# A change to a kernel

A Trainium2 kernel in raw Bass. Each change is traced through the code before it is run; then its result is given, and at the end why.

## The inputs

From the reference program:

~~~python
D_MODEL = 1024
BATCH = 1
SEQ = 128
DEPTH = 2
DEC_BATCH = 1
DEC_SEQ = 1024
PAST_LEN = 128
GRID_W = 64
N_RET_LAYERS = (DEPTH + 1) // 2
N_ATT_LAYERS = DEPTH // 2
HY_W = D_MODEL // 2
HY_EMB = 33
HY_BANDS = (HY_EMB - 1) // 2
HY_FF = 64
HY_TARGET = 1e-2
HY_FAST = 0.3
HY_SLOW = 1.5
RET_W = D_MODEL // 2
RET_HEADS = 4
RET_HEAD_DIM = RET_W // RET_HEADS
RET_CHUNK = 128
DIFF_HEADS = 8
DIFF_HEAD_DIM = D_MODEL // (2 * DIFF_HEADS)
Q_BLOCK = 128
ROPE_BASE = 10000.0
N_EXPERTS = 16
EC_FACTOR = 2
EXPERT_FF = 1024
EVEN_IN = 3 * HY_W + 4 * RET_W
EPS = 1e-6
kernel_name = "hyena_retnet_diffattn_ec_diffusion_step"
~~~

The reference program's inputs, by name, type and shape:

~~~text
x_prompt: float32 [1, 128, 1024]
x_sample: float32 [1, 1024, 1024]
state_ret: float32 [1, 1, 2, 4, 128, 128]
cache_k: float32 [1, 1, 128, 8, 128]
cache_v: float32 [1, 1, 128, 8, 128]
c: float32 [1, 1024]
c_ctx: float32 [1024]
w_mod: float32 [2, 1024, 6144]
b_mod: float32 [2, 6144]
norm1_g: float32 [2, 1024]
norm2_g: float32 [2, 1024]
w_in_even: float32 [1, 1024, 3584]
hy_short_w: float32 [1, 3, 1536]
hy_short_b: float32 [1, 1536]
hy_f1_w: float32 [1, 33, 64]
hy_f1_b: float32 [1, 64]
hy_freq1: float32 [1, 64]
hy_f2_w: float32 [1, 64, 64]
hy_f2_b: float32 [1, 64]
hy_freq2: float32 [1, 64]
hy_f3_w: float32 [1, 64, 2048]
hy_bias: float32 [1, 2, 512]
ret_decay: float32 [1, 2, 4]
w_out_even: float32 [1, 1024, 1024]
w_in_odd: float32 [1, 1024, 3072]
lam_q1: float32 [1, 64]
lam_k1: float32 [1, 64]
lam_q2: float32 [1, 64]
lam_k2: float32 [1, 64]
subln_g: float32 [1, 128]
w_out_odd: float32 [1, 1024, 1024]
moe_router: float32 [2, 1024, 16]
moe_wg: float32 [2, 16, 1024, 1024]
moe_wu: float32 [2, 16, 1024, 1024]
moe_wd: float32 [2, 16, 1024, 1024]
final_g: float32 [1024]
~~~

## The kernel

This version passes the check below. Parts that the changes do not touch are left out, as marked.

~~~python
from contextlib import ExitStack
import math
import numpy as np
import concourse.bass as bass
from concourse import mybir
ALU = mybir.AluOpType
ACT = mybir.ActivationFunctionType
AX = mybir.AxisListType
F32 = mybir.dt.float32
I32 = mybir.dt.int32
U32 = mybir.dt.uint32
P = 128
D = 1024
DK = D // P
LAT, CTX = 1024, 128
NT = LAT + CTX
T = NT // P
HW = 512
RH = 4
AH = 8
NE = 16
CAPL, CAPC = 2 * LAT // NE, 2 * CTX // NE
CAP = CAPL + CAPC
EPS = 1e-6
NS = 4
U = 4096
# ... lines 27 to 29 left out
def tables():
    def order(L):
        return np.concatenate([np.arange(0, L, 2), np.arange(1, L, 2)])
# ... lines 33 to 42 stand in the diff
    t["ctx_dft"] = np.stack([np.cos(a), np.sin(a), np.cos(a).T / CTX, np.sin(a).T / CTX], 1)
    feats, wins = [], []
    for L in (LAT, CTX):
        pos = np.arange(L, dtype=np.float32)
        tt = pos / np.float32(L - 1)
        ww = np.float32(2.0 * math.pi) * pos / np.float32(L)
# ... lines 49 to 72 left out
    t["iota"] = np.broadcast_to(i[None, :], (P, P))
    fr = (10000.0 ** (-np.arange(16, dtype=np.float32) / np.float32(16))).astype(np.float32)
    tok = np.arange(LAT)
    d = np.arange(P) % 64
    where = np.where((d // 32)[:, None] == 0, (tok // 64)[None, :], (tok % 64)[None, :]).astype(np.float32)
# ... lines 78 to 89 stand in the diff
        def sb(name, shape, dt=F32):
            return ctx.enter_context(nc.sbuf_tensor(name, shape, dt))
# ... lines 92 to 95 left out
        adds = {"n.ssq": T, "n.var": 3, "n.std": 3, "n.xn": T, "n.tA": T, "n.tD": T, "n.evA": T, "n.evD": T,
# ... lines 97 to 103 left out
                "e.gu": 8 * NE, "e.sg": 8 * NE, "e.hid": 8 * NE, "e.d": 8 * NE, "e.dn": 8 * NE,
                "e.to": NE, "e.rows": NE, "e.added": 16 * NE, "e.scattered": NE}
        carried = {"e.cast": ("e.pe_ctx", 0), "e.cb": ("e.pe_ctx", 1), "e.cx": ("e.pe_ctx", 5), "e.c0": ("e.pe_ctx", 10),
# ... lines 107 to 114 stand in the diff
            pre, k = shared.get(head + ".", (head + ".", 0))
            name = pre + tail if _ else name
            base, off = carried.get(name, (name, 0))
            return base, off + (k * adds[base] if k else 0), name
        def s(name):
            name = common(name)[0]
            if name not in made:
                made[name] = ctx.enter_context(nc.semaphore(name))
            return made[name]
        ahead = {"e.dn": 1, "e.to": 1, "e.rows": 1, "e.hid": 1, "e.scattered": 1}
        def at(name, value):
            base, off, name = common(name)
            return s(base), value + off + ahead.get(name, 0)
        ring = sb("ring", [P, NS, U])
        hT = sb("hT", [P, DK * NT])
        yT = sb("yT", [P, DK * NT])
        big = sb("big", [P, 2 * T * D])
# ... lines 132 to 134 left out
        colB = sb("colB", [P, 80])
# ... lines 136 to 141 left out
        cdft = sb("cdft", [P, 4, P])
# ... lines 143 to 149 left out
        ones = gstf[:, 0:P]
        gmv = gstf[:, 0:72].rearrange("p (j c) -> p j c", c=2)
        ps = ctx.enter_context(nc.psum_tensor("ps", [P, 8, 512], F32))
# ... lines 153 to 157 left out
        ud = nc.dram_tensor("hy_u", [12, P, NT], F32, kind="Internal").ap()
        kd = nc.dram_tensor("hy_spec", [2, 2, P, U], F32, kind="Internal").ap()
# ... lines 160 to 162 left out
        def unit(src, ready=None):
            units.append((src, ready))
            return len(units) - 1
        def w_units(w, cols):
            return [unit(w[:, c:c + 512].rearrange("(k p) n -> p k n", p=P)) for c in cols]
        mod_units = w_units(a["w_mod"][0], range(0, 6144, 512)) + w_units(a["w_mod"][1], range(0, 6144, 512))
# ... lines 169 to 177 stand in the diff
            w = a[("moe_wg", "moe_wu", "moe_wg", "moe_wu", "moe_wd", "moe_wd")[j]]
            c = (0, 0, 512, 512, 0, 512)[j]
# ... lines 180 to 187 left out
        def slot(n):
            return ring[:, n % NS, :]
        def landed(eng, n, more=0):
            eng.wait_ge(*at(f"slot{n % NS}_landed", 16 * (n // NS + 1) + more))
        def free(ins, n):
            ins.then_inc(s(f"slot{n % NS}_free"), 1)
        hTv = hT[:, :].rearrange("p (k t) -> p k t", k=DK)
        yTv = yT[:, :].rearrange("p (k t) -> p k t", k=DK)
# ... lines 196 to 209 left out
        fstage = big[:, 0:4096].rearrange("p (b f c) -> p b f c", b=2, f=4)
        fstagec = big[:, 4096:5120].rearrange("p (f c) -> p f c", f=2)
        ftmp = big[:, 5120:7168].rearrange("p (f c) -> p f c", f=4)
# ... lines 213 to 229 left out
        sm = [yT[:, i * 512:(i + 1) * 512] for i in range(2)]
        qfb = [yT[:, i:i + 1024].rearrange("p (d n) -> p d n", d=2) for i in (1024, 3072)]
# ... lines 232 to 244 stand in the diff
        va = big[:, 9216:18432].rearrange("p (t d) -> p t d", t=T)
        qTa = yTv
        cosT = misc[:, 0:1024]
        sinT = misc[:, 1024:2048]
        eb = hT[:, 0:4608].rearrange("p (b m k) -> p b m k", b=2, m=2)
# ... lines 250 to 252 left out
        ckT = hT[:, 7936:8960].rearrange("p (h t) -> p h t", h=AH)
# ... lines 254 to 262 left out
        sg = [big[:, 7552 + i * CAP:7552 + (i + 1) * CAP] for i in range(2)]
# ... lines 264 to 328 left out
        class Chain:
            def __init__(self, eng, name):
                self.eng, self.sem, self.n = eng, s(name), 0
            def raised(self, ins):
                ins.then_inc(self.sem, 1)
                self.n += 1
            def __call__(self, ins):
                self.raised(ins)
                self.eng.wait_ge(self.sem, self.n)
# ... lines 338 to 341 left out
        def _(sp):
            def first(dst, src, name):
                sp.dma_start(dst, src).then_inc(s(name), 16)
            def load(n):
                src, ready = units[n]
# ... lines 347 to 350 left out
                if n == swap_unit:
                    sp.sem_inc(s(f"slot{n % NS}_landed"), 16)
                    return
                dst = slot(n) if len(src.shape) == 2 else slot(n).rearrange("p (k n) -> p k n", k=src.shape[1])
                sp.dma_start(dst, src).then_inc(s(f"slot{n % NS}_landed"), 16)
            def experts(l):
                base = exp_units[l]
                def pair(i, last):
                    for ee in range(2):
                        for j in range(6):
                            n = base + 6 * ee + j
                            sp.wait_ge(*at(f"slot{n % NS}_free", n // NS + 3 * i))
                            sp.dma_start(slot(n).rearrange("p (k n) -> p k n", k=DK),
                                         expert_src(l, 2 * i + ee, j).rearrange("(k p) n -> p k n", p=P)
                                         ).then_inc(s(f"slot{n % NS}_landed"), 16)
# ... lines 366 to 396 left out
        def _(pool):
            def ld(dst, src, name):
                pool.dma_start(dst, src).then_inc(s(name), 16)
            pool.sem_inc(s("e.scattered"), ahead["e.scattered"])
            ld(small[:, :], tab["small"], "c.small")
            ld(cdft[:, :, :], tab["ctx_dft"], "c.small")
            pool.wait_ge(*at("c.rows", 16 * 9))
# ... lines 404 to 409 stand in the diff
                    ld(X[:, t, :], src, f"x{t}.landed")
            for o in range(2):
                if o == 1:
                    pool.wait_ge(*at("f.fold", 2))
# ... lines 414 to 422 stand in the diff
                    load_x(a["x_sample"][0], a["x_prompt"][0], (6, 5, 0, 1, 2, 3))
                pool.wait_ge(*at("f.specc_out", 16 * (o + 1)))
            load_x(a["x_sample"][0], a["x_prompt"][0], (4,))
            ld(rtab, tab["decay"], "r.tab")
            ld(dk[:, 0:1, :], a["ret_decay"].rearrange("o d h -> o (d h)").partition_broadcast(P), "r.tab")
            for i, name in enumerate(("lam_q1", "lam_k1", "lam_q2", "lam_k2")):
                ld(lamv[:, i:i + 1, :], a[name].partition_broadcast(P), "r.tab")
            for j in range(12):
                pool.wait_ge(*at("p.u", j + 1))
                pool.dma_start(ud[j], ubuf[j % 2]).then_inc(s(f"p.u_out{j % 2}"), 16)
# ... lines 433 to 436 left out
            for d, dst in ((0, sfwd), (1, sbwd[:, 7, :])):
                ld(dst.rearrange("p (h n) -> p h n", h=RH),
                   a["state_ret"][0, 0, d].rearrange("h p n -> p h n"), "r.s0")
            pool.wait_ge(*at("r.st", 9))
            for d in range(2):
# ... lines 442 to 452 stand in the diff
                    load_x(a["x_sample"][0], a["x_prompt"][0])
                else:
# ... lines 455 to 475 left out
            def experts(l):
                m = f"e{l}."
                pool.wait_ge(*at(m + "affT", 2))
                pool.dma_start(aftd, affT[:, 0:LAT]).then_inc(s(m + "aft_out"), 16)
# ... lines 480 to 482 left out
                def broadcast(e):
                    pool.dma_start(bc[e % 2].rearrange("p (o t) -> p o t", o=1),
                                   aftd[e:e + 1, :].partition_broadcast(P)).then_inc(s(m + f"bc{e % 2}"), 16)
                def gather(b):
                    pool.sem_inc(s("e.pool_turn"), 1)
# ... lines 488 to 493 left out
                for e in range(NE):
# ... lines 495 to 501 left out
                    pool.sem_inc(s("e.pool_turn"), 1)
# ... lines 503 to 540 left out
            for t in range(T):
                pool.wait_ge(*at("z.y", t + 1))
                dst = out[1][0, t * P:(t + 1) * P, :] if t < 8 else out[0][0]
# ... lines 544 to 547 left out
        def _(pe):
# ... lines 549 to 557 left out
            def sine_layer(n):
                if n:
                    pe.wait_ge(*at("f.sin", n))
                w, src = ((f1w, featT), (f2w, harg))[n]
# ... lines 562 to 584 left out
            for kind, o, j in start_plan:
# ... lines 586 to 607 left out
                else:
# ... lines 609 to 613 left out
                    kt, f = j // 2, j % 2
# ... lines 615 to 653 left out
            def retention():
# ... lines 655 to 660 left out
                pe.wait_ge(*at("r.ktev", T))
                def state(k, c):
# ... lines 663 to 668 left out
                    i.then_inc(s("r.stmm"), 1)
# ... lines 670 to 673 left out
                def scores(c):
# ... lines 675 to 679 left out
                    i.then_inc(s("r.sc"), 1)
                scores(0)
                for c in range(T):
# ... lines 683 to 694 left out
                    if c >= 2:
                        pe.wait_ge(*at("r.oev", c - 1))
# ... lines 697 to 704 left out
                for t in range(T):
                    pe.wait_ge(*at("r.on", t + 1))
                    if t >= 2:
                        pe.wait_ge(*at("r.otev", t - 1))
                    for h in range(RH):
                        i = tr(ps[:, 6 + t % 2, h * P:(h + 1) * P], vtok[:, t, h * P:(h + 1) * P], ident[:, :])
                    i.then_inc(s("r.ot"), 1)
# ... lines 712 to 790 stand in the diff
                for g in range(2):
                    for half in range(2):
                        for c in range(4):
                            i = mm(ps[:, 4 + 2 * g + half, c * P:(c + 1) * P],
                                   modc[:, l, 16 + 4 * half + c, g:g + 1].to_broadcast([P, P]), ident[:, :],
# ... lines 796 to 809 left out
                for n in us:
                    pe.sem_inc(s(f"slot{n % NS}_free"), 1)
                pe.wait_ge(*at(p + "x", 2 * T))
                pe.wait_ge(*at(p + "gev", 4))
            def experts(l):
                m = f"e{l}."
                base = exp_units[l]
                pe.wait_ge(*at(m + "tab", 64))
# ... lines 818 to 955 left out
            def attention():
# ... lines 957 to 986 left out
                def turn(src, before, nt, first=True, ninth=True, oev=None):
                    if first:
                        pe.wait_ge(*at("a.tev", before))
                        for t in range(min(nt, 8)):
                            if t == 4 and oev:
                                pe.wait_ge(*at("a.oev", oev))
                            i = tr(ps[:, 6 + t // 4, (t % 4) * P:(t % 4 + 1) * P], src(t), ident[:, :])
                            if t % 4 == 3 or t == nt - 1:
                                i.then_inc(s("a.t"), 1)
                    if ninth and nt == 9:
                        pe.wait_ge(*at("a.tev", before + 1))
                        tr(ps[:, 6, 0:P], src(8), ident[:, :]).then_inc(s("a.t"), 1)
# ... lines 999 to 1049 left out
        def _(act):
# ... lines 1051 to 1072 left out
            def norm(p, l, n, x_ready, groups=by_three):
# ... lines 1074 to 1082 left out
                for k, tiles in enumerate(groups):
# ... lines 1084 to 1089 left out
                    A(stat[:, 2, tiles[0]:tiles[0] + 3], stat[:, 1, tiles[0]:tiles[0] + 3], ACT.Sqrt
                      ).then_inc(s(p + "std"), 1)
# ... lines 1092 to 1104 left out
            def project_even():
                for j in range(len(even_jobs)):
# ... lines 1107 to 1111 left out
                    if j < 8:
                        dst = (qT if j < 4 else kT)[:, j % 4, :].rearrange("p (g t) -> p g t", g=3)
# ... lines 1114 to 1124 left out
            def retention():
                for t in range(T):
                    act.wait_ge(*at("r.kt", t + 1))
                    A(ktok[:, t, :], ps[:, 6 + t % 2, :], ACT.Copy).then_inc(s("r.ktev"), 1)
                for c in range(T):
                    act.wait_ge(*at("r.o", c + 1))
                    act.wait_ge(*at("r.vd", min(9 + c + 1, 16)))
                    A(vtok[:, c, :], ps[:, 4 + c % 2, :], ACT.Copy).then_inc(s("r.oev"), 1)
                act.wait_ge(*at("r.var", 1))
                A(gstf[:, 108:144], gstf[:, 108:144], ACT.Sqrt).then_inc(s("r.std"), 1)
                for t in range(T):
                    act.wait_ge(*at("r.ot", t + 1))
# ... lines 1137 to 1153 stand in the diff
                    for half in range(2):
                        A(grow[:, g, half * 512:(half + 1) * 512], ps[:, 4 + 2 * g + half, :], ACT.Copy
                          ).then_inc(s(f"o{l}.gev"), 1)
            def experts(l):
                m = f"e{l}."
                base = exp_units[l]
                for j in range(3):
                    act.wait_ge(*at(m + "lg", j + 1))
                    A(lpart[:, 384 * j:384 * (j + 1)], ps[:, j, 0:384], ACT.Copy).then_inc(s(m + "lpart"), 1)
                act.wait_ge(*at(m + "sub", 1))
                A(affm, affm, ACT.Exp).then_inc(s(m + "exp"), 1)
                for g in range(3):
                    act.wait_ge(*at(m + "at", g + 1))
                    w = 512 if g < 2 else P
                    A(affT[:, 512 * g:512 * g + w], ps[0:NE, 1 + g, 0:w], ACT.Copy).then_inc(s(m + "affT"), 1)
# ... lines 1169 to 1172 left out
                def found_out(e):
                    act.wait_ge(*at(m + "fr", e + 1))
                    A(found_rows, ps[:, 7, 0:P], ACT.Copy).then_inc(s(m + "frev"), 1)
                def context_in(g, ks, bk, n_done):
                    e0, n = ctx_groups[g]
                    w = n * CAPC
                    act.wait_ge(*at(m + "cx", n_done + 1))
# ... lines 1180 to 1185 left out
                for e in range(NE):
                    for f in range(8):
# ... lines 1188 to 1197 left out
                        A(sg[f % 2], ps[:, 3 + f % 2, 0:CAP], ACT.Silu).then_inc(s(m + "sg"), 1)
                        if e == 1 and f < 4:
                            context_in(1, (2 * f, 2 * f + 1), 2, 1 + f)
                    if e == NE - 1:
                        act.wait_ge(*at(m + "c0", 1))
                        A(gcT, ps[:, 7, 0:2 * P].rearrange("p (g n) -> p g n", g=2), ACT.Copy).then_inc(s(m + "c0ev"), 1)
# ... lines 1204 to 1217 left out
            def project_odd():
                act.wait_ge(*at("x8.stored", 16))
                for j in range(len(odd_jobs)):
# ... lines 1221 to 1224 left out
                    if j < 16:
                        dst = (qTa if j < 8 else kTa)[:, j % 8, :].rearrange("p (g t) -> p g t", g=3)
# ... lines 1227 to 1295 left out
        def _(dve):
            ts, tt, stt = nc.vector.tensor_scalar, nc.vector.tensor_tensor, nc.vector.scalar_tensor_tensor
            cp, rec, ms = nc.vector.tensor_copy, nc.vector.reciprocal, nc.vector.memset
            ch = Chain(dve, "dve.chain")
            dve.sem_inc(s("e.rows"), ahead["e.rows"])
            dve.sem_inc(s("e.hid"), ahead["e.hid"])
            ms(ones, 1.0).then_inc(s("f.ones"), 1)
# ... lines 1303 to 1305 left out
            cp(colB[:, 0:73], ps[:, 1, 0:73]).then_inc(s("c.cols"), 1)
            dve.wait_ge(*at("f.in", 16 * 8))
            def sine_layer(i):
                dve.wait_ge(*at("f.h12", i + 1))
                src = ps[0:64, 3 * i:3 * i + 3, 0:384]
# ... lines 1311 to 1317 left out
            def add_taps(o, j):
                dve.wait_ge(*at("f.abs", 18 * o + j + 1))
                g = int(j >= 16)
                tt(facc[:, g, :], habs[j % 2], facc[:, g, :], ALU.add).then_inc(s("f.acc"), 1)
                dve.wait_ge(*at("f.acc", 18 * o + j + 1))
# ... lines 1323 to 1331 left out
            for kind, o, j in start_plan:
# ... lines 1333 to 1337 left out
                elif kind == "tap":
                    if j == 0:
# ... lines 1340 to 1346 stand in the diff
                    if j:
                        add_taps(o, j - 1)
                    if j > 3 and j % 2 == 0:
                        sum_taps(j // 2 - 1)
                elif kind == "sum":
# ... lines 1352 to 1355 left out
                    dve.wait_ge(*at("f.sum", o + 1))
                    ch(ts(facc, ps[:, 4:6, :], EPS, None, ALU.add))
                    rec(facc, facc).then_inc(s("f.fold"), 1)
                    dve.wait_ge(*at("f.fold", o + 1))
                else:
# ... lines 1361 to 1377 stand in the diff
                    dve.wait_ge(*at("f.spec", 9 * o + j + 1))
            mod_columns(len(mod_units) - 1)
# ... lines 1380 to 1385 left out
            def rstd(p, k, tiles):
# ... lines 1387 to 1389 left out
                dve.wait_ge(*at(p + "std", k + 1))
# ... lines 1391 to 1411 left out
            def decays():
                dve.wait_ge(*at("r.tab", 16 * 6))
# ... lines 1414 to 1417 left out
                stt(dk[:, 1, :], dk[:, 0, :], -1.0, dk[:, 0, :], ALU.mult, ALU.max).then_inc(s("r.d"), 1)
# ... lines 1419 to 1429 left out
                for d in range(2):
                    ts(kdec[:, d, :], dk[:, 0, 4 * d:4 * d + 4], small[:, d:d + 1], None, ALU.mult)
                    for h in range(RH):
                        lg = dk[:, 0, 4 * d + h:4 * d + h + 1]
                        dst = (rmask if d == 0 else rarg)[:, h * P:(h + 1) * P]
# ... lines 1435 to 1459 left out
            def retention():
# ... lines 1461 to 1485 left out
                def weigh(c):
                    dve.wait_ge(*at("r.sc", c + 1))
# ... lines 1488 to 1497 left out
                def moments(t):
                    dve.wait_ge(*at("r.oev", t + 1))
# ... lines 1500 to 1506 left out
                for c in range(T):
                    if c + 1 < T:
                        weigh(c + 1)
                    if c < 7:
                        k = 9 + c
                        dve.wait_ge(*at("r.stmm", k + 1))
# ... lines 1513 to 1524 left out
                dve.wait_ge(*at("r.std", 1))
                ch(rec(gstf[:, 72:108], gstf[:, 108:144]))
                for t in range(T):
                    for h in range(RH):
                        j = 4 * t + h
                        v = vtok[:, t, h * P:(h + 1) * P]
                        i = ts(v, v, gmv[:, j, 0:1], gstf[:, 72 + j:73 + j], ALU.subtract, ALU.mult)
                    ch(i)
                    tt(vtok[:, t, :], vtok[:, t, :], gtok[:, t, :], ALU.mult).then_inc(s("r.on"), 1)
# ... lines 1534 to 1587 stand in the diff
                for t in range(T):
                    g = int(t == 8)
                    dve.wait_ge(*at(f"x{t}.landed", 16 * (2 + 2 * l if t < 8 else 2 + l)))
                    for half in range(2):
                        hs = slice(512 * half, 512 * half + 512)
                        dve.wait_ge(*at(p + "mm", 2 * t + half + 1))
# ... lines 1594 to 1597 left out
            def experts(l):
                m = f"e{l}."
                dve.wait_ge(*at(m + "tab", 64))
# ... lines 1601 to 1606 left out
                tt(affm, lg, wide(rowmax[:, 0, :]), ALU.subtract).then_inc(s(m + "sub"), 1)
# ... lines 1608 to 1617 left out
                def rank_tile(row, b, t):
                    mine = tg[:, b, t, 1:2]
                    t0 = P * t
# ... lines 1621 to 1792 left out
def kernel(**inputs):
# ... lines 1794 to 1796 left out
    arrays, a, tab = {}, {}, {}
# ... lines 1798 to 1800 left out
    for name, v in tables().items():
        arrays["tab_" + name] = v
        tab[name] = nc.dram_tensor("tab_" + name, v.shape, F32, kind="ExternalInput").ap()
# ... lines 1804 to 1807 left out
~~~

## The check

Each version is built for the chip and then run in the instruction-level simulator with its race detector on. The run must end, and the outputs must be finite and agree with the reference within bounds. A version can fail by a data race, a semaphore race, a deadlock, NaN or inf, wrong values, a read of memory that it has not written, or a refusal by the build. The simulator fills memory that was never written with NaN and refuses most reads of bytes that still belong to an earlier tile. The race detector takes semaphore waits and drains, with what follows from them, as order. Queue order serves between TensorE's matmuls and transposes, except in the row-tile case below; on another engine it does not order a compute instruction's write after an earlier compute instruction's read, whatever the distance. It also counts as data races, when nothing orders them, two engines on one PSUM bank and 32-partition quadrant, reads included; two matmuls from different row tiles of one tiling mode into one bank and quadrant; and two Pool instructions in which different Q7 cores both read or both write the same 16 partitions, the cores being counted from each operand's start partition. A wait on an engine's compute instruction covers its earlier compute instructions. Most reads of SBUF or PSUM bytes last written under another tensor's name are refused, padding included.

## Change 1, to the kernel above

~~~diff
--- before.py
+++ after.py
@@ -33,10 +33,16 @@
     t = {}
     n = order(LAT).astype(np.float64)
     w = 2 * np.pi * (np.arange(512) + 0.5) / (2 * LAT)
-    for name, f in (("cos", np.cos), ("sin", np.sin)):
-        m = f(n[:, None] * w[None, :])
+    bins = np.concatenate([np.arange(256), 511 - np.arange(256)])
+    side = np.where(np.arange(512) < 256, 1.0, -1.0)
+    for name, f, sg in (("cos", np.cos, np.ones(512)), ("sin", np.sin, side)):
+        m = f(n[:, None] * w[None, bins]) * sg[None, :]
         t["fwd_" + name] = m.reshape(8, P, 512).transpose(1, 0, 2)
-        t["inv_" + name] = (m.T / LAT).reshape(4, P, LAT).transpose(1, 0, 2)
+    n4 = (4 * np.arange(256)[None, :] + np.arange(4)[:, None]).reshape(-1).astype(np.float64)
+    a4 = n4[:, None] * w[None, 0:256]
+    c4 = np.stack([np.cos(a4), np.sin(a4)])
+    t["fwd4"] = c4.reshape(2, 8, P, 256).transpose(2, 0, 1, 3).reshape(P, U)
+    t["inv4"] = (c4.transpose(0, 2, 1) / LAT).reshape(2, 2, P, LAT).transpose(2, 0, 1, 3).reshape(P, U)
     nc_ = np.arange(CTX, dtype=np.float64)
     wc = 2 * np.pi * (np.arange(CTX) + 0.5) / (2 * CTX)
     a = nc_[:, None] * wc[None, :]
@@ -78,12 +84,6 @@
     ang = where * fr[d % 16][:, None]
     sign = np.where((d % 32) < 16, -1.0, 1.0)[:, None]
     t["rope"] = np.stack([np.cos(ang), np.sin(ang) * sign], 1)
-    for h in range(2):
-        t[f"fwd{h}"] = np.stack([np.reshape(t["fwd_" + f], (P, 8, 512))[:, :, 256 * h:256 * h + 256]
-                                 for f in ("cos", "sin")], 1).reshape(P, U)
-        t[f"inv{h}"] = np.stack([np.reshape(t["inv_" + f], (P, 4, 1024))[:, 2 * h:2 * h + 2]
-                                 for f in ("cos", "sin")], 1).reshape(P, U)
-    del t["inv_cos"], t["inv_sin"]
     return {k: np.ascontiguousarray(v.astype(np.float32)) for k, v in t.items()}
 def build(nc, a, out, tab):
     with ExitStack() as ctx:
@@ -107,8 +107,9 @@
                    "e.c1": ("e.pe_ctx", 11), "e.cm": ("e.pe_ctx", 13),
                    "e.cbev": ("e.act_ctx", 0), "e.cxev": ("e.act_ctx", 4), "e.c0ev": ("e.act_ctx", 9),
                    "e.c1ev": ("e.act_ctx", 12), "e.coh": ("e.dve_ctx", 0), "e.xctx": ("e.dve_ctx", 2),
-                   "a.kt": ("r.kt", T), "a.s": ("r.stmm", 16), "a.t": ("r.sc", T), "a.pv": ("h.x", 10),
-                   "a.ckT": ("r.ktev", T), "a.tev": ("r.oev", T), "a.e": ("h.vtev", 2 * T), "a.std": ("r.std", 1),
+                   "a.kt": ("r.kt", T), "a.s": ("r.stmm", 16), "a.t": ("r.sc", T), "a.pv": ("h.x", 8),
+                   "a.ckT": ("r.ktev", T), "a.tev": ("r.oev", T), "a.e": ("h.vtev", 4 * T), "h.xt": ("f.h3", 36), "h.cx": ("f.abs", 36), "h.cs": ("f.acc", 36),
+                   "h.Y": ("f.taps", 36), "h.uw": ("f.dftmm", 18), "h.yc": ("f.sum", 2), "a.std": ("r.std", 1),
                    "a.nm": ("r.sm", T), "a.a": ("r.qf", 8), "a.oev": ("r.on", T), "a.var": ("r.var", 1)}
         def common(name):
             head, _, tail = name.partition(".")
@@ -169,9 +170,9 @@
         even_units = w_units(a["w_in_even"][0], [1536, 2048, 2560, 3072, 0, 512, 1024])
         hy_units = []
         for o in range(2):
-            hy_units.append([unit(tab["fwd0"]), unit(tab["fwd1"]),
-                             unit(kd[o, 0], ("f.spec_out", 16 * 4 * (o + 1))), unit(kd[o, 1], None),
-                             unit(tab["inv0"]), unit(tab["inv1"])])
+            hy_units.append([unit(tab["fwd4"]),
+                             unit(kd[o, 0], ("f.spec_out", 32 * 4 * (o + 1))), unit(kd[o, 1], None),
+                             unit(tab["inv4"])])
         oute_units = w_units(a["w_out_even"][0], [0, 512])
         exp_units = {}
         def expert_src(l, e, j):
@@ -232,13 +233,15 @@
         vdec = yT[:, 2048:3072].rearrange("p (d n) -> p d n", d=2)
         sctx = yT[:, 3072:4096].rearrange("p (d n) -> p d n", d=2)
         bnb = yT[:, 4096:4312].rearrange("p (j c) -> p j c", c=6)
-        zT = [big[:, i * 4608:(i + 1) * 4608].rearrange("p (c t) -> p c t", c=4) for i in range(3)]
-        vt = big[:, 13824:18432].rearrange("p (t c) -> p t c", t=T)
-        spec = hT[:, 0:8192].rearrange("p (k f c) -> p k f c", k=4, f=4)
-        specc = hT[:, 8192:9216].rearrange("p (f c) -> p f c", f=2)
-        xh = yT[:, 0:2048].rearrange("p (f c) -> p f c", f=4)
-        xq = yT[:, 2048:4096].rearrange("p (f c) -> p f c", f=4)
-        ht = yT[:, 4096:4608]
+        zT = [big[:, i * 4608:(i + 1) * 4608].rearrange("p (c t) -> p c t", c=4) for i in range(2)]
+        vt = big[:, 13824:18432].rearrange("p (b t c) -> p b t c", b=2, t=T)
+        yb = [big[:, 9216 + 2048 * i:11264 + 2048 * i] for i in range(2)]
+        xe = yT[:, 2304:4352].rearrange("p (e f c) -> p e f c", e=4, f=2)
+        ctmp = yT[:, 4352:4608]
+        spec = [hT[:, 2048 * i:2048 * i + 2048].rearrange("p (r f c) -> p r f c", r=4, f=2) for i in range(3)]
+        wb = hT[:, 6144:8192].rearrange("p (e f c) -> p e f c", e=4, f=2)
+        specc = hT[:, 8192:9216].rearrange("p (b f c) -> p b f c", b=2, f=2)
+        hbrow = yT[:, 5760:6784].rearrange("p (l n) -> p l n", l=1)
         kctx = misc[:, :].rearrange("p (o f c) -> p o f c", o=2, f=2)
         grow = misc[:, :].rearrange("p (g d) -> p g d", g=2)
         kTa = big[:, 0:9216].rearrange("p (h t) -> p h t", h=AH)
@@ -404,6 +407,8 @@
             pool.wait_ge(*at("f.in", 16 * 8))
             ld(fwd_c, tab["fwd_cos"], "f.dft")
             ld(fwd_s, tab["fwd_sin"], "f.dft")
+            pool.wait_ge(*at("f.sin", 2))
+            ld(hbrow, a["hy_bias"].rearrange("l o c -> l (o c)").partition_broadcast(P), "f.hb")
             def load_x(src_l, src_c, tiles=range(T)):
                 for t in tiles:
                     src = src_l[t * P:(t + 1) * P, :] if t < 8 else src_c
@@ -414,9 +419,11 @@
                     load_x(a["x_sample"][0], a["x_prompt"][0], (8, 7))
                 for kt in range(4):
                     pool.wait_ge(*at("f.spec", 9 * o + 2 * kt + 2))
-                    pool.dma_start(kd[o, kt // 2, :, (kt % 2) * 2048:(kt % 2 + 1) * 2048],
-                                   fstage[:, kt % 2].rearrange("p f c -> p (f c)")).then_inc(s("f.spec_out"), 16)
-                    pool.wait_ge(*at("f.spec_out", 16 * (4 * o + kt + 1)))
+                    at_ = 2048 * (kt % 2) + 1024 * (kt // 2)
+                    for b in range(2):
+                        pool.dma_start(kd[o, b, :, at_:at_ + 1024].rearrange("p (f c) -> p f c", f=4),
+                                       fstage[:, kt % 2, :, 256 * b:256 * b + 256]).then_inc(s("f.spec_out"), 16)
+                    pool.wait_ge(*at("f.spec_out", 32 * (4 * o + kt + 1)))
                 pool.wait_ge(*at("f.spec", 9 * (o + 1)))
                 pool.dma_start(kcd[:, o, :, :], fstagec).then_inc(s("f.specc_out"), 16)
                 if o == 1:
@@ -442,11 +449,33 @@
                 pool.dma_start(out[2][0, 0, d].rearrange("h p n -> p h n"),
                                sctx[:, d, :].rearrange("p (h n) -> p h n", h=RH)).then_inc(s("r.sctx_out"), 16)
             pool.wait_ge(*at("r.o", T))
-            for i in range(3):
-                if i == 2:
-                    pool.wait_ge(*at("r.otev", T))
+            for i in range(2):
                 ld(zT[i], ud[4 * i:4 * i + 4].rearrange("c p t -> p c t"), f"h.u{i}")
             ld(kctx, kcd, "h.kctx")
+            def hyena():
+                ch = Chain(pool, "pool.chain")
+                tt = nc.gpsimd.tensor_tensor
+                for i in range(8):
+                    y = yb[i % 2].rearrange("p (g e f c) -> p g e f c", g=2, e=2, f=2)
+                    g = spec[i % 3]
+                    pool.wait_ge(*at("h.Y", i + 1))
+                    tt(wb[:, 0:2], y[:, :, 0], y[:, :, 1], ALU.add)
+                    tt(wb[:, 2:4], y[:, :, 0], y[:, :, 1], ALU.subtract).then_inc(s("h.uw"), 1)
+                    pool.wait_ge(*at("h.uw", i + 1))
+                    if i >= 3:
+                        pool.wait_ge(*at("h.y", 2 * ((i - 3) // 2) + 2))
+                    tt(g[:, 0], wb[:, 0], wb[:, 1], ALU.add)
+                    tt(g[:, 2], wb[:, 0], wb[:, 1], ALU.subtract)
+                    tt(g[:, 1, 0], wb[:, 2, 0], wb[:, 3, 1], ALU.subtract)
+                    tt(g[:, 1, 1], wb[:, 2, 1], wb[:, 3, 0], ALU.add)
+                    tt(g[:, 3, 0], wb[:, 2, 0], wb[:, 3, 1], ALU.add)
+                    tt(g[:, 3, 1], wb[:, 2, 1], wb[:, 3, 0], ALU.subtract).then_inc(s("h.spec"), 1)
+                    pool.wait_ge(*at("h.spec", i + 1))
+                    if i in (3, 5):
+                        b = (i - 3) // 2
+                        pool.wait_ge(*at("h.z", 2 * b + 2))
+                        ld(zT[1][:, 2 * b:2 * b + 2, :], ud[8 + 2 * b:10 + 2 * b].rearrange("c p t -> p c t"), f"h.u{2 + b}")
+            hyena()
             def after_mixer(l):
                 pool.wait_ge(*at(f"m{l}.big_free", 1))
                 if l == 0:
@@ -712,79 +741,83 @@
                 pe.wait_ge(*at("r.otev", T))
                 pe.wait_ge(*at("r.oev", T))
             def hyena():
-                for o in range(2):
-                    fwd0, fwd1, _, _, inv0, inv1 = hy_units[o]
+                def turn(p):
+                    o, b = p // 2, p % 2
                     if o == 0:
                         pe.wait_ge(*at("h.u0", 16))
                     else:
-                        pe.wait_ge(*at("h.z", 4))
+                        pe.wait_ge(*at("h.z", 2 * (p - 2) + 2))
+                    if p:
+                        pe.wait_ge(*at("h.cs", p))
+                    if p >= 2:
+                        pe.wait_ge(*at("h.x", 2 * (p - 2) + 2))
                     for m in range(T):
                         if m >= 2:
-                            pe.wait_ge(*at("h.vtev", T * o + m - 1))
-                        for c in range(4):
+                            pe.wait_ge(*at("h.vtev", T * p + m - 1))
+                        for c in range(2):
                             if m < 8:
-                                t0 = 2 * (m % 4) * P + m // 4
-                                src = zT[0][:, c, t0:t0 + 2 * P - 1:2]
+                                t0 = 512 * (m % 2) + m // 2
+                                src = zT[0][:, 2 * b + c, t0:t0 + 4 * P - 3:4]
                             else:
-                                src = zT[0][:, c, LAT:NT]
+                                src = zT[0][:, 2 * b + c, LAT:NT]
                             i = tr(ps[:, 6 + m % 2, c * P:(c + 1) * P], src, ident[:, :])
                         i.then_inc(s("h.vt"), 1)
-                    pe.wait_ge(*at("h.vtev", T * (o + 1)))
-                    fwd = [slot(n).rearrange("p (f t k) -> p f t k", f=2, t=8) for n in (fwd0, fwd1)]
-                    inv = [slot(n).rearrange("p (f k t) -> p f k t", f=2, k=2) for n in (inv0, inv1)]
-                    for j, kt in enumerate((4, 0, 1, 2, 3)):
-                        b = 4 * (j % 2)
-                        if j >= 2:
-                            pe.wait_ge(*at("h.xh", 5 * o + j - 1))
-                        if kt == 4:
+                    pe.wait_ge(*at("h.vtev", T * (p + 1)))
+                    for f in range(2):
+                        i = mm(ps[:, 7, 256 * f:256 * f + 256], cdft[:, f, :], vt[:, b, 8, :], start=True, stop=True)
+                    i.then_inc(s("h.cx"), 1)
+                def forward(p, kt):
+                    o, b = p // 2, p % 2
+                    i = 2 * p + kt
+                    landed(pe, hy_units[o][0])
+                    w = slot(hy_units[o][0]).rearrange("p (f t k) -> p f t k", f=2, t=8)[:, :, :, kt * P:(kt + 1) * P]
+                    if i:
+                        pe.wait_ge(*at("h.xt", i))
+                    for r in range(4):
+                        for f in range(2):
+                            for h in range(2):
+                                ins = mm(ps[:, r, 256 * f:256 * f + 256], w[:, f, 2 * r + h, :], vt[:, b, 2 * r + h, :],
+                                         start=h == 0, stop=h == 1)
+                    ins.then_inc(s("h.x"), 1)
+                def back_context(p):
+                    pe.wait_ge(*at("h.cs", p + 1))
+                    for c in range(2):
+                        cs = slice(c * P, (c + 1) * P)
+                        mm(ps[:, 6, cs], specc[:, p % 2, 0, cs], cdft[:, 2, :], start=True, stop=False)
+                        i = mm(ps[:, 6, cs], specc[:, p % 2, 1, cs], cdft[:, 3, :], start=False, stop=True)
+                    i.then_inc(s("h.yc"), 1)
+                def back(p, c):
+                    landed(pe, hy_units[p // 2][3])
+                    w = slot(hy_units[p // 2][3]).rearrange("p (f k t) -> p f k t", f=2, k=2)
+                    cs = slice(c * P, (c + 1) * P)
+                    if 2 * p + c:
+                        pe.wait_ge(*at("h.z", 2 * p + c))
+                    for kt in range(2):
+                        pe.wait_ge(*at("h.spec", 2 * p + kt + 1))
+                        g = spec[(2 * p + kt) % 3]
+                        for r in range(4):
                             for f in range(2):
-                                i = mm(ps[:, f, :], cdft[:, f, :], vt[:, 8, :], start=True, stop=True)
-                        else:
-                            if kt % 2 == 0:
-                                landed(pe, (fwd0, fwd1)[kt // 2])
-                            for f in range(4):
-                                for n in range(4):
-                                    tt_, ks = 4 * (f % 2) + n, slice((kt % 2) * P, (kt % 2 + 1) * P)
-                                    i = mm(ps[:, b + f, :], fwd[kt // 2][:, f // 2, tt_, ks], vt[:, tt_, :],
-                                           start=n == 0, stop=n == 3)
-                        i.then_inc(s("h.x"), 1)
-                        if kt == 1:
-                            pe.wait_ge(*at("h.x", 5 * o + 3))
-                            pe.sem_inc(s(f"slot{fwd0 % NS}_free"), 1)
-                    pe.wait_ge(*at("h.x", 5 * (o + 1)))
-                    pe.sem_inc(s(f"slot{fwd1 % NS}_free"), 1)
-                    def back(c, kts):
-                        b = 4 + 2 * (c % 2)
-                        cs = slice(c * P, (c + 1) * P)
-                        for par in range(2):
-                            for kt in kts:
-                                for f in range(2):
-                                    mm(ps[:, b + par, :], spec[:, kt, 2 * par + f, cs],
-                                       inv[kt // 2][:, f, kt % 2, par * 512:(par + 1) * 512],
-                                       start=kt == 0 and f == 0, stop=kt == 3 and f == 1)
-                    def back_context(c):
-                        cs = slice(c * P, (c + 1) * P)
-                        mm(ps[:, c % 2, 0:P], specc[:, 0, cs], cdft[:, 2, :], start=True, stop=False)
-                        mm(ps[:, c % 2, 0:P], specc[:, 1, cs], cdft[:, 3, :], start=False, stop=True
-                           ).then_inc(s("h.y"), 1)
-                    pe.wait_ge(*at("h.xh", 5 * o + 4))
-                    pe.wait_ge(*at("h.spec", 5 * o + 3))
-                    landed(pe, inv0)
-                    back(0, range(2))
-                    back(1, range(2))
-                    pe.wait_ge(*at("h.spec", 5 * o + 4))
-                    landed(pe, inv1)
-                    back(0, (2,))
-                    back(1, (2,))
-                    pe.wait_ge(*at("h.spec", 5 * (o + 1)))
-                    for c in range(4):
-                        if c >= 2:
-                            pe.wait_ge(*at("h.z", 4 * o + c - 1))
-                        back(c, range(4) if c >= 2 else (3,))
-                        back_context(c)
-                    pe.wait_ge(*at("h.y", 4 * (o + 1)))
-                    pe.sem_inc(s(f"slot{inv0 % NS}_free"), 1)
-                    pe.sem_inc(s(f"slot{inv1 % NS}_free"), 1)
+                                i = mm(ps[:, 4 + r // 2, 256 * (r % 2):256 * (r % 2) + 256], g[:, r, f, cs],
+                                       w[:, f, kt, 256 * r:256 * r + 256], start=kt == 0 and f == 0, stop=kt == 1 and f == 1)
+                    i.then_inc(s("h.y"), 1)
+                turn(0)
+                forward(0, 0)
+                forward(0, 1)
+                for p in range(4):
+                    if p < 3:
+                        turn(p + 1)
+                        forward(p + 1, 0)
+                    back_context(p)
+                    back(p, 0)
+                    if p < 3:
+                        forward(p + 1, 1)
+                        if p % 2 == 0:
+                            pe.wait_ge(*at("h.x", 2 * p + 4))
+                            pe.sem_inc(s(f"slot{hy_units[p // 2][0] % NS}_free"), 1)
+                    back(p, 1)
+                    if p % 2:
+                        pe.wait_ge(*at("h.y", 2 * p + 2))
+                        pe.sem_inc(s(f"slot{hy_units[p // 2][3] % NS}_free"), 1)
                 pe.wait_ge(*at("h.z", 8))
             def out_project(l, us):
                 p = f"o{l}."
@@ -1137,17 +1170,10 @@
                     A(yTv[:, 4:8, t * P:(t + 1) * P], ps[:, 6 + t % 2, :].rearrange("p (h n) -> p h n", h=RH),
                       ACT.Copy).then_inc(s("r.otev"), 1)
             def hyena():
-                for o in range(2):
+                for p in range(4):
                     for m in range(T):
-                        act.wait_ge(*at("h.vt", T * o + m + 1))
-                        A(vt[:, m, :], ps[:, 6 + m % 2, :], ACT.Copy).then_inc(s("h.vtev"), 1)
-                    for j in range(5):
-                        act.wait_ge(*at("h.x", 5 * o + j + 1))
-                        if 5 * o + j:
-                            act.wait_ge(*at("h.spec", 5 * o + j))
-                        b = 4 * (j % 2)
-                        nf = 4 if j else 2
-                        A(xh[:, 0:nf, :], ps[:, b:b + nf, :], ACT.Copy).then_inc(s("h.xh"), 1)
+                        act.wait_ge(*at("h.vt", T * p + m + 1))
+                        A(vt[:, p % 2, m, :], ps[:, 6 + m % 2, 0:2 * P], ACT.Copy).then_inc(s("h.vtev"), 1)
             def gate_rows(l):
                 act.wait_ge(*at(f"o{l}.g", 1))
                 for g in range(2):
@@ -1340,7 +1366,7 @@
                         dve.wait_ge(*at("f.win", 16))
                         ch(ms(facc, 0.0))
                         if o:
-                            dve.wait_ge(*at("f.spec_out", 64))
+                            dve.wait_ge(*at("f.spec_out", 128))
                             dve.wait_ge(*at("f.specc_out", 16))
                     dve.wait_ge(*at("f.h3", 18 * o + j + 1))
                     tt(FH[:, j // 2, j % 2, :], ps[:, j % 4, :], win[:, j // 2, :], ALU.mult).then_inc(s("f.taps"), 1)
@@ -1361,17 +1387,22 @@
                     dve.wait_ge(*at("f.dftmm", 9 * o + j + 1))
                     kt, f = j // 2, j % 2
                     b = 2 * (j % 3)
+                    hb = hbrow[:, 0, o * HW:(o + 1) * HW]
                     if j == 8:
                         for h in range(2):
                             i = tt(fstagec[:, h, :], ps[:, b + h, :], facc[:, 1, :], ALU.mult)
-                        i.then_inc(s("f.spec"), 1)
+                        ch(i)
+                        tt(fstagec[:, 0, :], fstagec[:, 0, :], hb, ALU.add).then_inc(s("f.spec"), 1)
                         dve.wait_ge(*at("f.spec", 9 * o + 9))
                         continue
                     for h in range(2):
                         i = tt(ftmp[:, h, :], ps[:, b + h, :], facc[:, 0, :], ALU.mult)
                     ch(i)
+                    if f == 0:
+                        dve.wait_ge(*at("f.hb", 16))
+                        ch(tt(ftmp[:, 0, :], ftmp[:, 0, :], hb, ALU.add))
                     if kt >= 2 and f == 0:
-                        dve.wait_ge(*at("f.spec_out", 16 * (4 * o + kt - 1)))
+                        dve.wait_ge(*at("f.spec_out", 32 * (4 * o + kt - 1)))
                     st = fstage[:, kt % 2]
                     tt(st[:, f, :], ftmp[:, 0, :], ftmp[:, 1, :], ALU.add)
                     tt(st[:, 2 + f, :], ftmp[:, 0, :], ftmp[:, 1, :], ALU.subtract).then_inc(s("f.spec"), 1)
@@ -1534,54 +1565,80 @@
             def hyena():
                 dve.wait_ge(*at("h.kctx", 16))
                 dve.wait_ge(*at("r.sctx_out", 32))
-                for o in range(2):
-                    xq3 = xq.rearrange("p (q f) c -> p q f c", q=2)
-                    A2 = xh[:, 0:2, :]
-                    B2 = xh[:, 2:4, :]
-                    dve.wait_ge(*at("h.xh", 5 * o + 1))
-                    kr, ks = kctx[:, o, 0, :], kctx[:, o, 1, :]
-                    tt(xq[:, 0, :], xh[:, 0, :], kr, ALU.mult)
-                    tt(xq[:, 1, :], xh[:, 1, :], ks, ALU.mult)
-                    tt(xq[:, 2, :], xh[:, 0, :], ks, ALU.mult)
-                    ch(tt(xq[:, 3, :], xh[:, 1, :], kr, ALU.mult))
-                    if o:
-                        dve.wait_ge(*at("h.y", 4))
-                    tt(specc[:, 0, :], xq[:, 0, :], xq[:, 1, :], ALU.subtract)
-                    tt(specc[:, 1, :], xq[:, 2, :], xq[:, 3, :], ALU.add).then_inc(s("h.spec"), 1)
-                    dve.wait_ge(*at("h.spec", 5 * o + 1))
-                    for kt in range(4):
-                        n = hy_units[o][2 + kt // 2]
-                        dve.wait_ge(*at("h.xh", 5 * o + kt + 2))
-                        xf = xh.rearrange("p (f e) c -> p f e c", f=2)
-                        tt(xq3[:, 0, :, :], xf[:, :, 0, :], xf[:, :, 1, :], ALU.add)
-                        ch(tt(xq3[:, 1, :, :], xf[:, :, 0, :], xf[:, :, 1, :], ALU.subtract))
-                        if kt % 2 == 0:
-                            landed(dve, n)
-                        K = slot(n).rearrange("p (b q f c) -> p b q f c", b=2, q=2, f=2)[:, kt % 2]
-                        xr, xs_, kr, ks = xq3[:, :, 0, :], xq3[:, :, 1, :], K[:, :, 0, :], K[:, :, 1, :]
-                        tt(A2, xr, kr, ALU.mult)
-                        ch(tt(B2, xs_, ks, ALU.mult))
-                        ch(tt(A2, A2, B2, ALU.subtract))
-                        tt(B2, xr, ks, ALU.mult)
-                        ch(tt(xs_, xs_, kr, ALU.mult))
-                        if kt % 2 == 1:
-                            dve.sem_inc(s(f"slot{n % NS}_free"), 1)
-                        ch(tt(B2, B2, xs_, ALU.add))
-                        tt(spec[:, kt, 0, :], xh[:, 0, :], xh[:, 1, :], ALU.add)
-                        tt(spec[:, kt, 1, :], xh[:, 2, :], xh[:, 3, :], ALU.add)
-                        tt(spec[:, kt, 2, :], xh[:, 0, :], xh[:, 1, :], ALU.subtract)
-                        tt(spec[:, kt, 3, :], xh[:, 2, :], xh[:, 3, :], ALU.subtract).then_inc(s("h.spec"), 1)
-                    dve.wait_ge(*at(f"h.u{o + 1}", 16))
-                    for c in range(4):
-                        dve.wait_ge(*at("h.y", 4 * o + c + 1))
-                        z = zT[0][:, c, :]
-                        hb = colB[:, 48 + 4 * o + c:49 + 4 * o + c]
-                        b = 4 + 2 * (c % 2)
-                        stt(z[:, 0:LAT:2], z[:, 0:LAT:2], hb, ps[:, b, :], ALU.mult, ALU.add)
-                        stt(z[:, 1:LAT:2], z[:, 1:LAT:2], hb, ps[:, b + 1, :], ALU.mult, ALU.add)
-                        ch(stt(z[:, LAT:NT], z[:, LAT:NT], hb, ps[:, c % 2, 0:P], ALU.mult, ALU.add))
-                        dst = z if o == 0 else yTv[:, c, :]
-                        tt(dst, z, zT[1 + o][:, c, :], ALU.mult).then_inc(s("h.z"), 1)
+                def item(p, kt):
+                    i = 2 * p + kt
+                    n = hy_units[p // 2][1 + p % 2]
+                    y = yb[i % 2].rearrange("p (a r f c) -> p a r f c", a=2, r=2, f=2)
+                    if i >= 2:
+                        dve.wait_ge(*at("h.uw", i - 1))
+                    dve.wait_ge(*at("h.x", i + 1))
+                    t = ps[:, 0:4, :].rearrange("p (a r) (f c) -> p a r f c", a=2, f=2)
+                    tt(y[:, 0], t[:, 0], t[:, 1], ALU.add)
+                    tt(y[:, 1], t[:, 0], t[:, 1], ALU.subtract).then_inc(s("h.xt"), 1)
+                    dve.wait_ge(*at("h.xt", i + 1))
+                    tt(xe[:, 0], y[:, 0, 0], y[:, 0, 1], ALU.add)
+                    tt(xe[:, 1], y[:, 0, 0], y[:, 0, 1], ALU.subtract)
+                    tt(xe[:, 2, 0], y[:, 1, 0, 0], y[:, 1, 1, 1], ALU.add)
+                    tt(xe[:, 2, 1], y[:, 1, 0, 1], y[:, 1, 1, 0], ALU.subtract)
+                    tt(xe[:, 3, 0], y[:, 1, 0, 0], y[:, 1, 1, 1], ALU.subtract)
+                    ch(tt(xe[:, 3, 1], y[:, 1, 0, 1], y[:, 1, 1, 0], ALU.add))
+                    landed(dve, n)
+                    K = slot(n).rearrange("p (k e f c) -> p k e f c", k=2, e=4, f=2)[:, kt]
+                    q = yb[i % 2].rearrange("p (e f c) -> p e f c", e=4, f=2)
+                    yc, ys, xr, xs_, kr, ks = q[:, :, 0], q[:, :, 1], xe[:, :, 0], xe[:, :, 1], K[:, :, 0], K[:, :, 1]
+                    tt(yc, xr, kr, ALU.mult)
+                    ch(tt(ys, xs_, ks, ALU.mult))
+                    ch(tt(yc, yc, ys, ALU.subtract))
+                    tt(ys, xr, ks, ALU.mult)
+                    ch(tt(xs_, xs_, kr, ALU.mult))
+                    if kt == 1:
+                        dve.sem_inc(s(f"slot{n % NS}_free"), 1)
+                    tt(ys, ys, xs_, ALU.add).then_inc(s("h.Y"), 1)
+                    dve.wait_ge(*at("h.Y", i + 1))
+                def context(p):
+                    o, b = p // 2, p % 2
+                    dve.wait_ge(*at("h.cx", p + 1))
+                    if p >= 2:
+                        dve.wait_ge(*at("h.yc", p - 1))
+                    kr, ks = (kctx[:, o, f, 256 * b:256 * b + 256] for f in range(2))
+                    xc_, xs_ = ps[:, 7, 0:256], ps[:, 7, 256:512]
+                    tt(specc[:, b, 0, :], xc_, kr, ALU.mult)
+                    ch(tt(ctmp, xs_, ks, ALU.mult))
+                    ch(tt(specc[:, b, 0, :], specc[:, b, 0, :], ctmp, ALU.subtract))
+                    tt(specc[:, b, 1, :], xc_, ks, ALU.mult)
+                    ch(tt(ctmp, xs_, kr, ALU.mult))
+                    tt(specc[:, b, 1, :], specc[:, b, 1, :], ctmp, ALU.add).then_inc(s("h.cs"), 1)
+                    dve.wait_ge(*at("h.cs", p + 1))
+                def gated(p, c):
+                    o, k = p // 2, 2 * (p % 2) + c
+                    if c == 0:
+                        dve.wait_ge(*at(f"h.u{o + 1 + o * (p % 2)}", 16))
+                    dve.wait_ge(*at("h.yc", p + 1))
+                    dve.wait_ge(*at("h.y", 2 * p + c + 1))
+                    dst = zT[0][:, k, :] if o == 0 else yTv[:, k, :]
+                    by_four = lambda v: v[:, 0:LAT].rearrange("p (m r) -> p r m", r=4)
+                    tt(by_four(dst), ps[:, 4:6, :].rearrange("p b (r m) -> p (b r) m", r=2), by_four(zT[1][:, k, :]), ALU.mult)
+                    tt(dst[:, LAT:NT], ps[:, 6, c * P:(c + 1) * P], zT[1][:, k, LAT:NT], ALU.mult).then_inc(s("h.z"), 1)
+                item(0, 0)
+                context(0)
+                item(0, 1)
+                item(1, 0)
+                context(1)
+                gated(0, 0)
+                item(1, 1)
+                gated(0, 1)
+                item(2, 0)
+                context(2)
+                gated(1, 0)
+                item(2, 1)
+                gated(1, 1)
+                item(3, 0)
+                context(3)
+                gated(2, 0)
+                item(3, 1)
+                gated(2, 1)
+                gated(3, 0)
+                gated(3, 1)
             def out_project(l):
                 p = f"o{l}."
                 dve.wait_ge(*at(p + "gev", 4))
~~~

### Trace

1. Hunks in order.
- tables: `fwd_cos`/`fwd_sin` columns are permuted; `fwd4` and `inv4` replace `fwd0/1` and `inv0/1`.
- carried: `h.xt`, `h.cx`, `h.cs`, `h.Y`, `h.uw`, `h.yc` ride on `f.*` semaphores; the offsets of `a.pv` and `a.e` change.
- `hy_units`: four units per order instead of six.
- Views: two `zT`, double `vt`, new `yb`, `xe`, `ctmp`, `wb`, three-deep `spec`, double `specc`, `hbrow`.
- Pool start: `hbrow` load; two `kd` stores per kt.
- Pool later: `hyena()` with GpSimd adds, `wb`, `spec`, reloads of `zT[1]`.
- PE: `turn`, `forward`, `back_context`, `back`; banks 0-3, 4-5, 6, 7.
- ACT: only the `vt` evacuation remains.
- DVE start: bias added to the spectra, `f.spec_out` thresholds doubled.
- DVE hyena: `item`, `context`, `gated`.

2. Tables. `n4` orders samples by residue, 256 per residue, so tile `2*r+h` is half h of residue r. `fwd4` is [P,2,8,256] = 4096 and `inv4` is [P,2,2,1024] = 4096, as U. The permuted bins 511-k have frequency π/2-w, with the sine stored negated by `side`. `xe[:,2,1]` = (S0-S2)-(C1-C3) is that negated sine, and `xe[:,3,1]` = (S0-S2)+(C1-C3) is the true sine at 512+k. Spectrum and input therefore carry the same signs.

3. Carried offsets. `f.h3`, `f.abs` and `f.acc` end at 18*1+17+1 = 36; `f.taps` is raised once per tap, 36; `f.dftmm` ends at 18; `f.sum` at 2. `forward` runs 8 times, matching `a.pv` at 8, and `h.vtev` rises 4*9 = 36, matching 4*T. These close.

4. `kd` layout. For kt=3, `at_` = 2048+1024 = 3072, a block [4,256]. The reader views `(k e f c)`: k=1, e=2..3. `hbrow` is added to the cosine even part, so both E+O and E-O receive it, and the delta's sine is zero. Each kt raises `f.spec_out` by 32: order 0 ends at 128, which the tap restart waits for, and the reuse wait `32*(4*o+kt-1)` covers both stores of kt-2. This agrees. The earlier use of yT[5760:6784] lies in left-out lines and is not judged.

5. Ring. Hyena units drop from 12 to 8, so later units shift by 4 and keep their slot modulo NS=4. PE frees `fwd4` after `h.x` 2p+4 (p=0: 4; p=2: 8), `inv4` after `h.y` 4 and 8, and DVE frees each `kd` unit at kt==1 after the `ch` that covers both reads of K. One free per unit.

6. DVE `item`. `t` is `ps[:, 0:4, :]`, and `tt(y[:, 0], t[:, 0], t[:, 1], ALU.add)` takes two tensor inputs from PSUM, as does the subtract after it. The Trainium skill's PSUM page says a VectorE instruction may take at most one, and that given two the second reads as zeros with no error reported. Does that stop the build? The page describes silence, and no printed line shows a builder check, so a refusal is possible but not established. On silicon it gives wrong sums. Finding kept: a fault, with its first sign uncertain.

7. The rest of `item`. `yb[i%2]` is rewritten after `h.uw` i-1, which says Pool finished reading item i-2's `yb`. In-place products are separated by `ch`; the last add raises `h.Y`, and DVE waits on it. `xe` is yT[2304:4352] and `ctmp` ends at 4608; `gated(2,·)` writes yT[0:2304], and `gated(3,·)` writes 2304:4608 after item(3,1). No overlap in time.

8. Pool. `wb` is read after `h.uw` i+1 and rewritten after `h.spec`. `spec[i%3]`: i=3 waits `h.y` 2, i=5 waits 4, i=7 waits 6, each the end of the `back` pair that reads the replaced buffer. All operands start at partition 0 in SBUF, so the core split is the same. At i=3 the load waits `h.z` 2, after gated(0,1) has read `zT[1]` k=0,1; at i=5, `h.z` 4. `gated(2,0)` waits `h.u2`, `gated(3,0)` waits `h.u3`.

9. Deadlock question. PE for p=1: turn(2) needs `h.z` 2; forward(2,0); back(1,0) needs `h.spec` 4, which is Pool i=3 behind `h.y` 2; forward(2,1); back(1,1) needs `h.z` 3, from gated(1,0). DVE runs item(2,0), context(2), gated(1,0), item(2,1), gated(1,1). Each wait is met by something earlier. For p=2, turn(3) needs `h.z` 4 = gated(1,1), before item(3,0). No cycle.

10. Banks 0-5 and 7. `forward` rewrites 0-3 after `h.xt` i. `back(p,c)` rewrites 4-5 after `h.z` 2p+c. Bank 7 is retransposed after `h.cs` p, so after `context(p-1)` read it. `vt[b]` is refilled after `h.x` 2(p-2)+2, passed to ACT through `h.vt`. `specc` is refilled after `h.yc` p-1. These hold.

11. Bank 6. It holds transposes and the output of `back_context(p)`: `mm(ps[:, 6, cs], ...)`, columns 0:256. Its readers are both `gated(p,0)` and `gated(p,1)`: `tt(dst[:, LAT:NT], ps[:, 6, c * P:(c + 1) * P], ...)`. What keeps `back_context(p)` behind `gated(p-1,1)`? Its own wait is only `pe.wait_ge(*at("h.cs", p + 1))`.
- p=1: turn(2) ran just before and waited `h.z` 2, so gated(0,1) is done.
- p=2: turn(3) waited `h.z` 4, so gated(1,1) is done.
- p=3: `if p < 3` skips the turn. The last `h.z` wait PE passed is in back(2,1): `h.z` 2*2+1 = 5, which is gated(2,0) only.

12. The last trip in full. PE: back(2,1) raises `h.y` to 6, then back_context(3) waits `h.cs` 4. DVE raised `h.cs` to 4 in context(3), which stands before gated(2,0), so that wait is already met. PE at once writes ps[:, 6, 0:256]. DVE: gated(2,1) waits `h.yc` 3 and `h.y` 6, then reads banks 4-5 and afterwards ps[:, 6, 128:256]. `h.y` 6 comes from the instruction just ahead of the write; `h.z` 6 is first waited for in back(3,0), after the write. Nothing orders the two, in the same bank and quadrants and the same bytes. The DVE read expects sequence p=2 and can receive p=3.

13. Could another wait cover it? back_context(3) has no other; `h.spec` 7 and 8 are waited for later, inside back(3,0), and neither implies gated(2,1). The suspicion stands as a missing order, present on every schedule.

14. Weighing. The unordered bank-6 write against gated(2,1)'s read follows from printed lines alone. The two-PSUM-input adds are a second fault: a builder check would make it a refusal before any run, and a model of the zero read would make it wrong values, but neither is shown. The forecast is a data race on PSUM bank 6 between back_context(3) and gated(2,1), with refusal over the PSUM pair as the main alternative.

Verdict before the run: it fails with a data race (chance of passing: 4 in 100).

### Result

The version was refused by the build.

~~~text
AssertionError: tensor_tensor: in0 and in1 cannot both be in PSUM; an instruction reads at most one non-scalar input from PSUM (copy one to SBUF first)
  line 1321, in build: @block.vector
  line 1831, in _: hyena()
  line 1622, in hyena: item(0, 0)
  line 1576, in item: tt(y[:, 0], t[:, 0], t[:, 1], ALU.add)
~~~

## Trying a fix

Step 6 found it: line 1576's `in0` and `in1` are `t[:, 0]` and `t[:, 1]`, both PSUM. Copying `t[:, 1]` into idle `xe` cures it. Also mended: step 11's missing order, and `back`, whose `r` 1 and 3 starts clear written-bits `kt` 1 needs.

~~~diff
--- before.py
+++ after.py
@@ -781,4 +781,6 @@
                     ins.then_inc(s("h.x"), 1)
                 def back_context(p):
+                    if p:
+                        pe.wait_ge(*at("h.z", 2 * p))
                     pe.wait_ge(*at("h.cs", p + 1))
                     for c in range(2):
@@ -793,8 +795,8 @@
                     if 2 * p + c:
                         pe.wait_ge(*at("h.z", 2 * p + c))
-                    for kt in range(2):
-                        pe.wait_ge(*at("h.spec", 2 * p + kt + 1))
-                        g = spec[(2 * p + kt) % 3]
-                        for r in range(4):
+                    pe.wait_ge(*at("h.spec", 2 * p + 2))
+                    for r in range(4):
+                        for kt in range(2):
+                            g = spec[(2 * p + kt) % 3]
                             for f in range(2):
                                 i = mm(ps[:, 4 + r // 2, 256 * (r % 2):256 * (r % 2) + 256], g[:, r, f, cs],
@@ -1574,6 +1576,7 @@
                     dve.wait_ge(*at("h.x", i + 1))
                     t = ps[:, 0:4, :].rearrange("p (a r) (f c) -> p a r f c", a=2, f=2)
-                    tt(y[:, 0], t[:, 0], t[:, 1], ALU.add)
-                    tt(y[:, 1], t[:, 0], t[:, 1], ALU.subtract).then_inc(s("h.xt"), 1)
+                    ch(cp(xe[:, 0:2], t[:, 1]))
+                    tt(y[:, 0], t[:, 0], xe[:, 0:2], ALU.add)
+                    tt(y[:, 1], t[:, 0], xe[:, 0:2], ALU.subtract).then_inc(s("h.xt"), 1)
                     dve.wait_ge(*at("h.xt", i + 1))
                     tt(xe[:, 0], y[:, 0, 0], y[:, 0, 1], ALU.add)
~~~

Each add now has one PSUM input; `ch` orders the copy, and `h.xt` precedes the overwrite of `xe`. `h.z` 6 puts `gated(2, 1)` before `back_context(3)`, and it needs only `h.y` 6 and `h.yc` 3, both already issued, so no cycle arises. Each output group in banks 4 and 5 now finishes before the next start clears bits. The main risk is `hbrow` overlapping left-out users of `yT`, with semaphore totals next; a pass is likelier than not. Chance of passing: 72 in 100.

The patched version passed the check.

The run bears out the three edits together; none was tested alone, and nothing was run on a chip. The patch cures the refusal. It gives up `back` starting `kt` 0 before `h.spec` 2p+2, and DVE takes on the copy, which ACT could do instead. The forecast's "it needs only `h.y` 6 and `h.yc` 3" is false: `gated(2, 1)` also stands behind `item(3, 1)`, which waits for `h.x` 8 and `h.uw` 6; PE and Pool supply both without the new wait.

## Why change 1 failed

The rule is the one step 6 quotes from the Trainium skill's PSUM page, and the builder enforces it. Before the change ACT copied the banks into `xh`, so the adds read SBUF only.

The patched `back` rests on a second rule of that page: a matmul that starts a group clears the written bits of its whole bank, on the quadrants it writes. Before the change each output group of `back` had a bank to itself, `b + par`. No run tried this fault alone.

On a chip. The build refuses this version, so no program exists and nothing reaches a chip.

The trace in hindsight. Step 6 found the cause and the rule, then called a refusal "not established"; step 14 ranked the bank-6 race above it. The check already lists "a refusal by the build", and the build precedes any simulated race, so an operand breaking a stated rule should have ranked first.

Steps 11 to 13 hold in the code, though no run showed the race: nothing keeps `back_context(3)` behind `gated(2,1)`. The patched version adds `pe.wait_ge(*at("h.z", 2 * p))`, which at p=3 supplies that order.

Step 10 is false in closing banks 4 and 5; it checked only rewrites. In `back`, `for kt` encloses `for r in range(4)`. At kt=0 the `start` of r=1 clears the written bits of bank 4 where r=0 holds its partial, so r=0's kt=1 product overwrites it; r=2 and r=3 repeat this in bank 5. On a chip that would give wrong values, though no run reached it. The patched version puts `for r` outside `for kt`, so each group ends before the next starts.

To carry over. When a change feeds VectorE straight from matmul banks, count the PSUM tensor inputs of each instruction, and rank a broken operand rule that the build can check ahead of any race, since the build comes first. When two accumulation groups share a bank and a 32-partition quadrant, check that no group's `start` falls between another group's matmuls.
